# A change to a kernel

A Trainium2 kernel in raw Bass. Each change is traced through the code before it is run; then its result is given, and at the end why.

## The inputs

From the reference program:

~~~python
D_MODEL = 2048
BATCH = 1
SEQ = 256
DEPTH = 1
GRID_W = 64
N_META = 16
EPS = 1e-6
NEG_INF = -1e30
NA_HEADS = 8
NA_HEAD_DIM = 128
NA_WIN_ROWS = 8
NA_WIN_COLS = 16
NA_COL_BLOCK = 16
NA_KEY_COLS = NA_COL_BLOCK + NA_WIN_COLS
MLA_HEADS = 8
MLA_Q_RANK = 512
MLA_KV_RANK = 256
MLA_NOPE_DIM = 128
MLA_ROPE_DIM = 64
MLA_V_DIM = 128
MLA_QK_DIM = MLA_NOPE_DIM + MLA_ROPE_DIM
ROPE_THETA = 10000.0
Q_BLOCK = 128
D_FF = 5632
CONV_W = 3
NA_WIDTH = NA_HEADS * NA_HEAD_DIM
MLA_WIDTH = MLA_HEADS * MLA_V_DIM
D_MIX = NA_WIDTH + MLA_WIDTH
IN_COLS = 3 * NA_WIDTH + MLA_Q_RANK + MLA_KV_RANK + MLA_ROPE_DIM
IN_SPLITS = [NA_WIDTH, 2 * NA_WIDTH, 3 * NA_WIDTH, 3 * NA_WIDTH + MLA_Q_RANK, 3 * NA_WIDTH + MLA_Q_RANK + MLA_KV_RANK]
HEAD_DIM = 128
MOBA_HEADS = 8
MOBA_BLOCK = 256
MOBA_TOPK = 3
MOBA_Q_CHUNK = 32
SB_HEADS = 8
SB_Q_BLOCK = 128
POOL_WINDOWS = (2, 4, 8, 16)
POOL_GROUPS = len(POOL_WINDOWS)
POOL_GROUP = 256
POOL_WIDTH = POOL_GROUP * POOL_GROUPS
N_BRANCH = 3
def setup_inputs(seed=0):
    out = dict(first_inputs(seed))
    for name, value in second_inputs(seed + 1).items():
        if name != "x":
            out[name + "_2"] = value
    return out
def setup_inputs(seed=0):
    import zlib
    import numpy as np
    out = dict(_drawn_inputs(seed))
    spreads = {}
    factors = {'conv_b': 8.0,
     'norm_mix_2': 6.208,
     'norm_ffn_2': 17.829,
     'pool_scale_2': 8.0,
     'norm_final_2': 7.919,
     'rel_bias_2': 4.884}
    for name, (base, spread) in spreads.items():
        noise = np.random.default_rng([zlib.crc32(name.encode()), seed]).standard_normal(out[name].shape)
        drawn = base * np.exp(spread * noise) if base else spread * noise
        out[name] = __import__('jax').numpy.asarray(drawn.astype(out[name].dtype))
    for name, factor in factors.items():
        out[name] = (out[name] * factor).astype(out[name].dtype)
    return out
~~~

## The kernel

This version passes the check below. Parts that the changes do not touch are left out, as marked.

~~~python
from contextlib import ExitStack
import numpy as np
import concourse.bass as bass
from concourse import mybir
F32 = mybir.dt.float32
F32R = mybir.dt.float32r
ACT = mybir.ActivationFunctionType
ALU = mybir.AluOpType
AX_X = mybir.AxisListType.X
P = 128
D = 2048
DB = D // P
META = 16
SEQ = 256
L = META + SEQ
Q0 = META - 2
NQ = L - Q0
QT = 3
QR = NQ // QT
KR = -(-L // 3)
KR2 = L - 2 * KR
LN_EXP = "natural_log_exp_and_others"
HEADS = 8
EPS = 1e-6
NEG = -1e30
FF = 5632
FFB = FF // P
GRID = 64
ROWS = SEQ // GRID
RPR, RPW = 15, 2 * GRID - 1
ROPE = 64
CQB, CKVB = 4, 2
MLA_QK = 192
WINDOWS = (2, 4, 8, 16)
DISTS = 2 * SEQ - 1
COPIES = 32
BUCKETS = 32
GC = 512
CE = 1024
RING = 4
WARM = 7
AHEAD = 2
CD = DB // 2
CF = FFB // 2
CH = HEADS // 2
VEC_SIZES = dict(mix_g=DB, ffn_g=DB, conv_w=3 * FFB, conv_b=FFB, cq_g=CQB, ckv_g=CKVB, na_q_g=1,
                 na_k_g=1, q_nope_g=1, q_rope_g=1, k_nope_g=1, k_rope_g=1, out_g=DB, mix2_g=DB,
                 ffn2_g=DB, final_g=DB, pool_scale=HEADS)
VEC = {name: sum(list(VEC_SIZES.values())[:i]) for i, name in enumerate(VEC_SIZES)}
NVEC = sum(VEC_SIZES.values())
class At:
    def __init__(self, n=0, g=0):
        self.n, self.g = n, g
    def past(self, chunks, groups):
        return At(self.n + chunks, self.g + groups)
class Turn:
    def __init__(self, at, i, chunks, groups):
        assert chunks % RING == 0
        self.first, self.i, self.chunks, self.groups = at, i, chunks, groups
def chunks_behind(at, j=0):
    return at.n + j if isinstance(at, At) else at.i * at.chunks + (at.first.n + j)
def groups_behind(at, per, j=0):
    return at.g * per + j if isinstance(at, At) else at.i * (at.groups * per) + (at.first.g * per + j)
def shifted(at, chunks, groups):
    if isinstance(at, At):
        return at.past(chunks, groups)
    return Turn(at.first.past(chunks, groups), at.i, at.chunks, at.groups)
def slot_of(at, j):
    return (at.n + j if isinstance(at, At) else at.first.n + j) % RING
def loads_of_slot(at, j):
    if isinstance(at, At):
        return (at.n + j) // RING + 1
    return at.i * (at.chunks // RING) + ((at.first.n + j) // RING + 1)
def build(nc, hT, wts, vecs, ident, ones, tril, triu, cos_sin, rp, meta_b, na_mask, relT, onehot,
          neg, inv_count, out):
    NCH = wts.shape[0]
    dist_dram = nc.dram_tensor("distances", (COPIES, HEADS, DISTS + 1), F32, kind="Internal").ap()
    with ExitStack() as ctx:
        def sb(name, shape, dt=F32):
            return ctx.enter_context(nc.sbuf_tensor(name, shape, dt))
        def sem(name):
            return ctx.enter_context(nc.semaphore(name))
# ... lines 83 to 100 left out
        BIG = 90496
        arena = (nc.sbuf_usable_end - BIG) // 32 * 32
        assert nc.sbuf_base <= arena
        def at(name, offset, shape, dt=F32):
            return nc.alloc_sbuf_tensor_at(name, shape, dt, offset=arena + offset)
# ... lines 106 to 114 left out
        mixbh = at("mixbh", 65280, [P, HEADS, L], F32R)
        mixbl = at("mixbl", 47872, [P, HEADS, L], F32R)
# ... lines 117 to 129 left out
        oq = at("oq", T0, [P, 4, NQ])
# ... lines 131 to 158 left out
        SBN = 3 * P
# ... lines 160 to 174 left out
        acc = ctx.enter_context(nc.psum_tensor("acc", [P, 4, 512], F32))
        aux = ctx.enter_context(nc.psum_tensor("aux", [P, 4, 512], F32))
# ... lines 177 to 181 left out
        block_done = sem("block_done")
        bank_free = sem("bank_free")
# ... lines 184 to 201 left out
        STEPS = ("sqn", "sq", "sqa", "vc", "sums", "rs", "qk", "vtp", "vt", "scores", "sx", "exp", "p", "pt", "ptc", "ptd", "pv", "out", "done")
        S = {k: {s: sem(f"{k}_{s}") for s in STEPS} for k in ("na", "mla", "moba")}
        SB = {s: sem(f"sb_{s}") for s in ("copy", "z", "v", "zs", "ln", "sp", "cum", "u", "exp", "a", "pv", "out", "done")}
        class Att:
            def __init__(self, kind, rows, tiles, keys, key_rows, scale, sx, pt, vt, osq, small, ss):
                self.sx, self.pt, self.vt, self.osq, self.small, self.ss = sx, pt, vt, osq, small, ss
                self.kind, self.rows, self.tiles, self.keys, self.scale = kind, rows, tiles, keys, scale
                self.nq = rows * tiles
                self.kt = [(k // key_rows, k, min(key_rows, keys - k)) for k in range(0, keys, key_rows)]
                self.s = S[kind]
        NA = Att("na", QR, QT, L, KR, float(P) ** -0.5, sx_na, pt_na, vt_na, osq_na, small_na, ss_na)
        MLA = Att("mla", QR, QT, L, KR, float(MLA_QK) ** -0.5, sx, pt, vt, osq, small, ss)
        MOBA = Att("moba", P, SEQ // P, SEQ, P, float(P) ** -0.5, sx, pt, vt, osq, small, ss)
        AT_CQ = At()
        AT_CKV = AT_CQ.past(CD, 1)
        AT_QUP = AT_CKV.past(CD, 1)
        AT_KVUP = AT_QUP.past(6, 3)
        AT_QKV = AT_KVUP.past(4, 4)
        AT_OUTB = AT_QKV.past(6 * CD, 6)
        AT_OUTA = AT_OUTB.past(4 * CH, 4)
        AT_FFN = AT_OUTA.past(4 * CH, 4)
        AT_DOWN = AT_FFN.past(11 * 2 * CD, 22)
        AT_IN2 = AT_DOWN.past(4 * CF, 4)
        AT_IN2S = AT_IN2.past(6 * CD, 6)
        AT_MERGEA = AT_IN2S.past(8 * CD, 8)
        AT_POOL = AT_MERGEA.past(4 * (CD + CH), 8)
        AT_MERGE = AT_POOL.past(2, 2)
# ... lines 229 to 231 left out
        AT_END = AT_DOWN2.past(4 * CF, 4)
        assert nc.sbuf_base <= arena
        assert AT_END.n + RING == NCH
        NCONST = 3 * 16
        NA_DMAS = 7
        MOBA_LOADS = 2 * (P // COPIES) * 16
        def flat(ap):
            return ap.rearrange("p e n -> p (e n)")
# ... lines 240 to 242 left out
            def load(n, slot):
                sp.dma_start(raw[:, slot, :], wts[bass.ds(n, 1)].rearrange("c p f -> p (c f)"))\
                    .then_inc(raw_landed[slot], 16)
            sp.dma_start(vec[:], vecs).then_inc(vec_landed, 16)
            def load_h(q):
                sp.dma_start(h[:, 4 * q:4 * q + 4, :], hT[:, 4 * q:4 * q + 4, :]).then_inc(h_landed[q], 16)
# ... lines 249 to 269 left out
        def _(pool):
# ... lines 271 to 282 left out
            with pool.Fori(0, HEADS) as i:
# ... lines 284 to 296 left out
                pool.wait_ge(bias_landed, i * (16 * NA_DMAS) + 16 * NA_DMAS)
                pool.tensor_tensor(bias[0:QR], bias[0:QR], mask_s[0:QR], ALU.add).then_inc(bias_masked, 1)
            pool.wait_ge(dist_stored, 16)
            pool.wait_ge(chunk_used, AT_IN2.n + 1)
# ... lines 301 to 312 left out
            def then(ins):
                steps[0] += 1
                ins.then_inc(pool_step, 1)
                pool.wait_ge(pool_step, steps[0])
# ... lines 317 to 333 left out
        def _(act):
            def high_part(at, j):
                j += AHEAD
                act.wait_ge(raw_landed[slot_of(at, j)], loads_of_slot(at, j) * 16)
                if not (isinstance(at, At) and at.n + j < RING):
                    act.wait_ge(chunk_used, chunks_behind(at, j - RING + 1))
                act.activation(whi[:, slot_of(at, j), :], raw[:, slot_of(at, j), :], ACT.Copy).then_inc(hi_ready, 1)
            def high_parts(at, count, first=0):
                for j in range(first, count):
                    high_part(at, j)
            def inv_rms(dst, src, n_features, wait, wait_n, done):
                act.wait_ge(wait, wait_n)
                act.activation(dst, src, ACT.Ln, scale=1.0 / n_features, bias=eps_s[:, 0:1])
                act.drain()
                act.activation(dst, dst, ACT.Exp, scale=-0.5).then_inc(done, 1)
            def residual(at, b0, gain, cols, dst_cols, chunks, first=0, ahead=False):
                high_parts(at, chunks, first)
                if ahead:
                    high_part(shifted(at, chunks, 1), 0)
                for ob in range(4):
                    act.wait_ge(bank_free, groups_behind(at, 4, 4 + ob + 1))
                    if gain is not None:
                        act.activation(xh[:, bass.ds(b0 + ob, 1), dst_cols], h[:, bass.ds(b0 + ob, 1), cols],
                                       ACT.Copy, scale=vec[:, bass.ds(b0 + (VEC[gain] + ob), 1)])\
                            .then_inc(xh_ready, 1)
                n = cols.stop - cols.start
                act.activation(quad_b[:, :, 0:n], h[:, bass.ds(b0, 4), cols], ACT.Square).then_inc(sq_ready, 1)
            def exponentials(a, hd):
                act.wait_ge(a.s["sx"], hd + 1)
                src, scale = (aux, a.scale) if a is MLA else (a.sx, 1.0)
                for t in range(a.tiles):
                    last = act.activation(a.sx[0:a.rows, t, 0:a.keys], src[0:a.rows, t, 0:a.keys], ACT.Exp,
                                          bias=a.small[0:a.rows, 0, t:t + 1], scale=scale,
                                          accum_out=a.small[0:a.rows, 1, t:t + 1])
                last.then_inc(a.s["exp"], 1)
            def copy_transposed(a, hd):
                act.wait_ge(a.s["pt"], hd + 1)
                r = a.kt[0][2]
                act.activation(a.pt[0:r, 0:2, 0:a.nq], aux[0:r, 0:2, 0:a.nq], ACT.Copy).then_inc(a.s["ptc"], 1)
            def copy_values_transposed(a):
                act.activation(flat(a.vt[0:KR, 0:2, :]), aux[0:KR, 3, 0:2 * P], ACT.Copy)
                act.activation(a.vt[0:KR2, 2, :], aux[0:KR2, 3, 2 * P:3 * P], ACT.Copy).then_inc(a.s["vt"], 1)
            def outputs(a, hd, dst, gain):
                act.wait_ge(a.s["pv"], hd + 1)
                act.activation(flat(dst[:, bass.ds(hd, 1), 0:NQ]), aux[:, 3, 0:NQ], ACT.Copy,
                               scale=vec[:, bass.ds(hd + gain, 1)])
                act.activation(a.osq[:], aux[:, 3, 0:NQ], ACT.Square).then_inc(a.s["out"], 1)
            def mla_squares(hd):
                act.activation(sq2[:, 0, :], flat(qnope[:, bass.ds(hd, 1), :]), ACT.Square)
                act.activation(sq2[:, 1, :], flat(knope[:, bass.ds(hd, 1), :]), ACT.Square).then_inc(MLA.s["sqn"], 1)
                act.activation(vc[:], flat(vmla[:, bass.ds(hd, 1), :]), ACT.Copy)
            def mla_rope_squares(hd):
                act.activation(sqr[:], flat(qrope[:, bass.ds(hd, 1), :]), ACT.Square)
                act.activation(qg[:], flat(qrope[:, bass.ds(hd, 1), :]), ACT.Copy,
                               scale=vec[0:ROPE, VEC["q_rope_g"]:VEC["q_rope_g"] + 1]).then_inc(MLA.s["sq"], 1)
            def na_squares(hd):
                act.wait_ge(bank_free, 4 + 4 * (AT_QKV.g + 3 * (hd // 4) + 2))
                act.activation(sq2_na[:], qkv[:, 0:2 * HEADS, :].rearrange("p (s e) n -> p s e n", e=HEADS)
                               [:, :, hd, :], ACT.Square).then_inc(NA.s["sq"], 1)
            def na_values(hd):
                act.wait_ge(bank_free, 4 + 4 * (AT_QKV.g + 3 * (hd // 4) + 3))
                act.activation(vc_na[:], qkv[:, 2 * HEADS + hd, :], ACT.Copy).then_inc(NA.s["vc"], 1)
# ... lines 396 to 413 left out
            def latent(at, k0, blocks, gain, c0):
                act.wait_ge(bank_free, groups_behind(at, 4, 4 + 4))
                for k in range(blocks):
                    act.activation(lath[:, k0 + k, c0:L], quad_a[:, k, c0:L], ACT.Copy,
                                   scale=vec[:, gain + k:gain + k + 1])
                return act.activation(quad_b[:, 0:blocks, c0:L], quad_a[:, 0:blocks, c0:L], ACT.Square)
            high_parts(AT_CKV, 2)
            latent(AT_CQ, 0, CQB, VEC["cq_g"], Q0).then_inc(lat_hi, 1)
            high_parts(AT_CKV, 4, 2)
            inv_rms(rs_a[:, Q0:L], aux[:, 3, Q0:L], CQB * P, lat_sum, 1, lat_rs)
# ... lines 424 to 500 left out
            def norm_in_first_group(at, k, done=0):
                high_parts(at, CD - 1, done)
                inv_rms(rstd[:], aux[:, 3, 0:L], D, ss_sum, k, rs_ready)
                high_part(at, CD - 1)
            def ffn(start, turn0, k, before_silu):
                def turn(at, i, first):
                    norm_in_first_group(at, k, 1) if first else high_parts(at, CD)
                    high_parts(shifted(at, CD, 1), before_silu)
                    act.wait_ge(silu_in, i + (turn0 + 1))
                    act.activation(quad_b[:, :, 0:SEQ], quad_b[:, :, 0:SEQ], ACT.Silu).then_inc(silu_out, 1)
                    high_parts(shifted(at, CD, 1), CD, before_silu)
                    act.wait_ge(bank_free, groups_behind(at, 4, 4 + 8))
                    act.activation(acth[:, bass.ds(i * 4, 4), :], quad_a[:, :, 0:SEQ], ACT.Copy).then_inc(act_hi, 1)
                turn(start, 0, True)
                with act.Fori(1, 11) as i:
                    turn(Turn(start, i, 2 * CD, 2), i, False)
# ... lines 517 to 543 left out
            def gate(at):
                act.wait_ge(bank_free, groups_behind(at, 4, 4 + 4))
                act.activation(quad_a[:, :, 0:SEQ], quad_a[:, :, 0:SEQ], ACT.Sigmoid).then_inc(gate_out, 1)
# ... lines 547 to 601 left out
            def times_final_g(b):
                act.activation(h[:, b, META:L], h[:, b, META:L], ACT.Copy,
                               scale=vec[:, VEC["final_g"] + b:VEC["final_g"] + b + 1]).then_inc(hg_ready, 1)
# ... lines 605 to 619 left out
        def _(dve):
            def low_part(at, j):
                j += AHEAD
                dve.wait_ge(hi_ready, chunks_behind(at, j + 1))
                dve.tensor_tensor(wlo[:, slot_of(at, j), :], raw[:, slot_of(at, j), :],
                                  whi[:, slot_of(at, j), :].bitcast(F32), ALU.subtract).then_inc(lo_ready, 1)
            def low_parts(at, count, first=0):
                for j in range(first, count):
                    low_part(at, j)
            def wait_block(at, chunks, ob):
                if ob < 3:
                    dve.wait_ge(block_done, groups_behind(at, 3, ob + 1))
                else:
                    dve.wait_ge(chunk_used, chunks_behind(at, chunks))
            def times_rms(at, chunks, dst, cols, scale=None, rows=P):
                scale = rstd if scale is None else scale
                n = cols.stop - cols.start
                for ob in range(4):
                    wait_block(at, chunks, ob)
                    dve.tensor_tensor(dst(ob), acc[0:rows, ob, 0:n], scale[0:rows, cols], ALU.mult)\
                        .then_inc(bank_free, 1)
            def add_squares(n):
                for ob in range(4):
                    if ob:
                        dve.drain()
                    last = dve.tensor_tensor(ss[:, L - n:L], ss[:, L - n:L], quad_b[:, ob, 0:n], ALU.add)
                return last
            def residual(at, b0, chunks, gain, cols, dst_cols, xh0, sq0, scale=None, first=0, ahead=False):
                low_parts(at, chunks, first)
                n = cols.stop - cols.start
                for ob in range(4):
# ... lines 651 to 656 left out
                    hb = flat(h[:, bass.ds(b0 + ob, 1), cols])
                    dve.tensor_tensor(hb, src, hb, ALU.add).then_inc(bank_free, 1)
                if ahead:
                    low_part(shifted(at, chunks, 1), 0)
# ... lines 661 to 672 left out
            def scaled_scores(a, hd, bias=None, bias_ready=None):
                R, T, K = a.rows, a.tiles, a.keys
                dve.wait_ge(a.s["scores"], hd + 1)
                if bias is None:
                    dve.tensor_reduce(a.small[0:R, 3, 0:T], aux[0:R, 0:T, 0:K], AX_X, ALU.max, negate=True)
                    dve.drain()
                    dve.tensor_scalar(a.small[0:R, 0, 0:T], a.small[0:R, 3, 0:T], a.scale, None, ALU.mult)\
                        .then_inc(a.s["sx"], 1)
                    return
                dve.wait_ge(*bias_ready)
                dve.scalar_tensor_tensor(a.sx[0:R, 0:T, 0:K], aux[0:R, 0:T, 0:K], a.scale, bias[0:R, 0:T, 0:K],
                                         ALU.mult, ALU.add).then_inc(bias_free, 1)
                dve.drain()
                dve.tensor_reduce(a.small[0:R, 0, 0:T], a.sx[0:R, 0:T, 0:K], AX_X, ALU.max, negate=True)\
                    .then_inc(a.s["sx"], 1)
            def probabilities(a, hd):
                R, T, K = a.rows, a.tiles, a.keys
                dve.wait_ge(a.s["exp"], hd + 1)
                dve.reciprocal(a.small[0:R, 2, 0:T], a.small[0:R, 1, 0:T])
                dve.drain()
                for t in range(T):
                    last = dve.tensor_scalar(a.sx[0:R, t, 0:K], a.sx[0:R, t, 0:K], a.small[0:R, 2, t:t + 1], None,
                                             ALU.mult)
                last.then_inc(a.s["p"], 1)
            def copy_transposed(a, hd):
                dve.wait_ge(a.s["pt"], hd + 1)
                dve.tensor_copy(a.pt[0:KR2, 2, 0:a.nq], aux[0:KR2, 2, 0:a.nq]).then_inc(a.s["ptd"], 1)
            def outputs(a, hd, hi, lo, gain):
                dve.wait_ge(a.s["out"], hd + 1)
                dve.scalar_tensor_tensor(flat(lo[:, bass.ds(hd, 1), 0:NQ]), aux[:, 3, 0:NQ], vec[:, bass.ds(hd + gain, 1)],
                                         flat(hi[:, bass.ds(hd, 1), 0:NQ]).bitcast(F32), ALU.mult, ALU.subtract)
                dve.tensor_tensor(a.ss[:, Q0:L], a.ss[:, Q0:L], a.osq[:], ALU.add).then_inc(a.s["done"], 1)
            def rotated(dst, src):
                dve.drain()
                dve.tensor_tensor(dst[0:ROPE // 2], src[ROPE // 2:ROPE], sin_s[ROPE // 2:ROPE], ALU.mult)
                dve.tensor_tensor(dst[ROPE // 2:ROPE], src[0:ROPE // 2], sin_s[0:ROPE // 2], ALU.mult)
                dve.drain()
                dve.tensor_tensor(src, src, cos_s, ALU.mult)
                dve.drain()
                dve.tensor_tensor(dst, dst, src, ALU.add)
            def add_key_rope_squares(hd):
                dve.wait_ge(MLA.s["sqn"], hd + 1)
                dve.tensor_tensor(sq2[0:ROPE, 1, :], sq2[0:ROPE, 1, :], kpe_sq, ALU.add)
            def add_query_rope_squares(hd):
                dve.wait_ge(MLA.s["sq"], hd + 1)
                dve.tensor_tensor(sq2[0:ROPE, 0, :], sq2[0:ROPE, 0, :], sqr[:], ALU.add).then_inc(MLA.s["sqa"], 1)
            def mla_normed(hd):
                dve.wait_ge(MLA.s["rs"], hd + 1)
                dve.scalar_tensor_tensor(qn[:, 0:NQ], flat(qnope[:, bass.ds(hd, 1), Q0:L]),
                                         vec[:, VEC["q_nope_g"]:VEC["q_nope_g"] + 1], sq2[:, 0, Q0:L],
                                         ALU.mult, ALU.mult)
                dve.scalar_tensor_tensor(kn[:], flat(knope[:, bass.ds(hd, 1), :]),
                                         vec[:, VEC["k_nope_g"]:VEC["k_nope_g"] + 1], sq2[:, 1, :],
                                         ALU.mult, ALU.mult)
                dve.tensor_tensor(kr[:], kpe, sq2[0:ROPE, 1, :], ALU.mult)
                dve.drain()
                dve.tensor_tensor(qr[:, 0:NQ], sqr[:, Q0:L], sq2[0:ROPE, 0, Q0:L], ALU.mult)\
                    .then_inc(MLA.s["qk"], 1)
            def na_normed(hd):
                dve.wait_ge(NA.s["rs"], hd + 1)
                dve.scalar_tensor_tensor(qn_na[:, 0:NQ], qkv[:, hd, Q0:L],
                                         vec[:, VEC["na_q_g"]:VEC["na_q_g"] + 1], sq2_na[:, 0, Q0:L], ALU.mult, ALU.mult)
                dve.scalar_tensor_tensor(kn_na[:], qkv[:, HEADS + hd, :],
                                         vec[:, VEC["na_k_g"]:VEC["na_k_g"] + 1], sq2_na[:, 1, :], ALU.mult, ALU.mult)\
                    .then_inc(NA.s["qk"], 1)
            dve.memset(vc[:], 0.0).then_inc(warm_ready, 1)
            dve.memset(eps_s[:], EPS)
            dve.memset(ss[:], 0.0)
            for q in (qnope[:, :, 0:Q0], qrope[:, :, 0:Q0], qkv[:, 0:HEADS, 0:Q0]):
                dve.memset(q, 0.0)
            dve.drain()
            dve.sem_inc(bank_free, 4)
            dve.sem_inc(eps_ready, 1)
# ... lines 746 to 765 left out
            dve.wait_ge(rs_ready, 1)
            times_rms(AT_CQ, CD, lambda ob: quad_a[:, ob, Q0:L], slice(Q0, L))
            dve.memset(ss[:], 0.0)
            low_parts(AT_CKV, 2)
            dve.wait_ge(lat_hi, 1)
            for k in range(CQB):
                last = dve.scalar_tensor_tensor(latl[:, k, Q0:L], quad_a[:, k, Q0:L],
                                                vec[:, VEC["cq_g"] + k:VEC["cq_g"] + k + 1],
                                                lath[:, k, Q0:L].bitcast(F32), ALU.mult, ALU.subtract)
            last.then_inc(lat_ready, 1)
            low_parts(AT_CKV, CD, 2)
# ... lines 777 to 787 left out
            for g in range(3):
# ... lines 789 to 792 left out
                if g < 2:
                    times_rms(at, 2, lambda ob: qnope[:, 4 * g + ob, Q0:L], slice(Q0, L), rs_a)
                    continue
                for ob in range(4):
                    wait_block(at, 2, ob)
                    dve.tensor_tensor(qrope[:, 2 * ob, Q0:L], acc[0:ROPE, ob, 0:NQ], rs_a[0:ROPE, Q0:L], ALU.mult)
                    dve.tensor_tensor(qrope[:, 2 * ob + 1, Q0:L], acc[ROPE:P, ob, 0:NQ], rs_a[ROPE:P, Q0:L], ALU.mult)\
                        .then_inc(bank_free, 1)
            dve.wait_ge(consts_landed, NCONST)
# ... lines 802 to 808 left out
            dve.wait_ge(dist_sum, 1)
            dve.tensor_tensor(dist, aux[0:HEADS, 0, 0:DISTS + 1], neg_s[:], ALU.add).then_inc(dist_ready, 1)
            dve.memset(ss_na[:], 0.0)
            for j in range(6 * CD):
                hd, step = j // 6, j % 6
                na = hd - 4
                def evict_group():
                    if j % CD == CD - 1:
                        half, part = divmod(j // CD, 3)
                        c0 = 0 if part else Q0
                        times_rms(AT_QKV.past(j - CD + 1, j // CD), CD,
                                  lambda ob: qkv[:, part * HEADS + 4 * half + ob, c0:L], slice(c0, L))
                if step == 0:
                    add_key_rope_squares(hd)
                    if hd:
                        outputs(MLA, hd - 1, mixbh, mixbl, VEC["out_g"] + HEADS)
                    add_query_rope_squares(hd)
                    low_part(AT_QKV, j)
                    if na >= 0:
                        na_normed(na)
                elif step == 1:
                    rotated(sqr[:], qg[:])
                    low_part(AT_QKV, j)
                    evict_group()
                    mla_normed(hd)
                elif step == 2:
                    if na == 0:
                        dve.wait_ge(dist_stored, 16)
                    if na >= 0:
                        scaled_scores(NA, na, bias, (bias_masked, na + 1))
                    low_part(AT_QKV, j)
                elif step == 3:
                    if na >= 0:
                        probabilities(NA, na)
                    scaled_scores(MLA, hd)
                    low_part(AT_QKV, j)
                    evict_group()
                elif step == 4:
                    if na >= 0:
                        copy_transposed(NA, na)
                    probabilities(MLA, hd)
                    low_part(AT_QKV, j)
                else:
                    copy_transposed(MLA, hd)
                    if na >= 0:
                        outputs(NA, na, mixah, mixal, VEC["out_g"])
                    low_part(AT_QKV, j)
                    evict_group()
            for hd in range(4, HEADS):
                at = AT_OUTB.past((hd - 4) * CH, hd - 4)
                if hd == 4:
                    outputs(MLA, HEADS - 1, mixbh, mixbl, VEC["out_g"] + HEADS)
                    dve.drain()
                    dve.sem_inc(ss_ready, 1)
                else:
                    outputs(NA, hd - 1, mixah, mixal, VEC["out_g"])
                na_normed(hd)
                low_part(at, 0)
                scaled_scores(NA, hd, bias, (bias_masked, hd + 1))
                low_part(at, 1)
                probabilities(NA, hd)
                low_part(at, 2)
                copy_transposed(NA, hd)
                low_part(at, 3)
                if hd == 4:
                    dve.wait_ge(rs_ready, 2)
                    dve.memset(ss[:], 0.0)
                for ob in range(4):
                    wait_block(at, CH, ob)
                    dve.tensor_tensor(oq[:, ob, :], acc[:, ob, 0:NQ], rs_b[:, 0:NQ], ALU.mult).then_inc(bank_free, 1)
                dve.drain()
                hq = h[:, 4 * (hd - 4):4 * (hd - 3), Q0:L]
                dve.tensor_tensor(hq, hq, oq[:], ALU.add)
            outputs(NA, HEADS - 1, mixah, mixal, VEC["out_g"])
            dve.drain()
            dve.sem_inc(ss_ready, 1)
            low_parts(AT_OUTA, 2)
            dve.wait_ge(rs_ready, 3)
            residual(AT_OUTA, 0, CH, "ffn_g", slice(Q0, L), slice(Q0, L), lambda b: DB + b, 5, rs_a, 2, True)
            with dve.Fori(1, 4) as i:
                residual(Turn(AT_OUTA, i, CH, 1), i * 4, CH, "ffn_g", slice(Q0, L), slice(Q0, L),
                         lambda b: i * 4 + (DB + b), i + 5, rs_a, 1, True)
            dve.memset(quad_a[:, :, NQ:NQ + 1], 0.0)
            def ffn(start, turn0, k, conv):
                c0 = Q0 if conv else META
                nt = L - c0
                def turn(at, i, done=0):
                    low_parts(at, CD, done)
                    dve.wait_ge(rs_ready, k)
                    times_rms(at, CD, lambda ob: (quad_a if conv else quad_b)[:, ob, 0:nt], slice(c0, L))
                    dve.drain()
                    if conv:
                        for tap in range(3):
                            low_part(shifted(at, CD, 1), tap)
                            if tap:
                                dve.drain()
                            for ob in range(4):
                                w = vec[:, bass.ds(i * 4 + (VEC["conv_w"] + tap * FFB + ob), 1)]
                                src = quad_a[:, ob, 1 + tap:1 + tap + SEQ]
                                if tap == 0:
                                    last = dve.tensor_scalar(quad_b[:, ob, 0:SEQ], src, w,
                                                             vec[:, bass.ds(i * 4 + (VEC["conv_b"] + ob), 1)],
                                                             ALU.mult, ALU.add)
                                else:
                                    last = dve.scalar_tensor_tensor(quad_b[:, ob, 0:SEQ], src, w, quad_b[:, ob, 0:SEQ],
                                                                    ALU.mult, ALU.add)
                        last.then_inc(silu_in, 1)
                    else:
                        dve.sem_inc(silu_in, 1)
                    at = shifted(at, CD, 1)
                    low_parts(at, CD, 3 if conv else 0)
                    dve.wait_ge(silu_out, i + (turn0 + 1))
                    dve.tensor_tensor(quad_b[:, :, 0:SEQ], quad_b[:, :, 0:SEQ],
                                      rstd[:, META:L].unsqueeze(1).to_broadcast([P, 4, SEQ]), ALU.mult)
                    dve.drain()
                    for ob in range(4):
                        wait_block(at, CD, ob)
                        dve.tensor_tensor(quad_a[:, ob, 0:SEQ], acc[:, ob, 0:SEQ], quad_b[:, ob, 0:SEQ], ALU.mult)\
                            .then_inc(bank_free, 1)
                    dve.wait_ge(act_hi, i + (turn0 + 1))
# ... lines 929 to 947 left out
            with dve.Fori(0, HEADS) as i:
                at = Turn(AT_IN2S, i, CD, 1)
                for j in range(CD):
                    low_part(at, j)
                    if j == 0:
                        scaled_scores(MOBA, i, bias2, (bias_landed, i * MOBA_LOADS + (16 * NA_DMAS * HEADS + MOBA_LOADS)))
                    elif j == 2:
                        probabilities(MOBA, i)
                    elif j == 5:
                        dve.wait_ge(MOBA.s["out"], i + 1)
                        dve.tensor_tensor(flat(yal[:, bass.ds(i, 1), :]), aux[:, 3, 0:SEQ],
# ... lines 959 to 961 left out
            def gates(at):
                times_rms(at, CD, lambda ob: quad_a[:, ob, 0:SEQ], slice(META, L))
            def branch(at, i, gate_n, dst):
                dve.wait_ge(gate_out, gate_n)
                for ob in range(4):
                    wait_block(at, CH, ob)
                    dve.tensor_tensor(dst(ob), acc[:, ob, 0:SEQ], quad_a[:, ob, 0:SEQ], ALU.mult).then_inc(bank_free, 1)
            dve.wait_ge(tables_landed, 48)
            with dve.Fori(0, 4) as i:
                start = Turn(AT_MERGEA, i, CD + CH, 2)
                for j in range(CD + CH):
# ... lines 973 to 978 left out
                    if step == 0:
                        dve.wait_ge(SB["z"], hd + 1)
                        dve.tensor_scalar(sbz[:], aux[:, 0, 0:SBN], float(P) ** -0.5, None, ALU.mult).then_inc(SB["zs"], 1)
                    elif step == 1:
                        dve.wait_ge(SB["ln"], hd + 1)
                        dve.scalar_tensor_tensor(sbs[:], sbz[:], 0.0, sbl[:], ALU.max, ALU.add)
                        dve.drain()
                        for c in (0, 2 * P):
                            last = dve.tensor_tensor(sbs[:, c:c + P], sbs[:, c:c + P], triu_s[:], ALU.mult)
                        last.then_inc(SB["sp"], 1)
                        dve.scalar_tensor_tensor(sbz[:], sbz[:], 0.0, sbl[:], ALU.min, ALU.subtract)
                        dve.drain()
                    elif step == 3:
                        dve.wait_ge(SB["cum"], hd + 1)
                        dve.tensor_tensor(sbz[:], sbz[:], aux[:, 2, 0:SBN], ALU.subtract).then_inc(SB["u"], 1)
                    elif step == 4:
                        dve.wait_ge(SB["exp"], hd + 1)
                        for c in (0, 2 * P):
                            last = dve.tensor_tensor(sbl[:, c:c + P], sbl[:, c:c + P], triu_s[:], ALU.mult)
                        last.then_inc(SB["a"], 1)
                    elif step == 5:
                        dve.wait_ge(SB["out"], hd + 1)
                        dve.tensor_tensor(flat(ycl[:, bass.ds(hd, 1), :]), aux[:, 3, 0:SEQ],
# ... lines 1002 to 1011 left out
            with dve.Fori(0, 4) as i:
                for b in range(2):
# ... lines 1014 to 1018 left out
                    branch(at, i, i * 2 + (5 + b), lambda ob: quad_b[:, ob, 0:SEQ])
                    dve.drain()
                    mq4 = msum[:, bass.ds(i * 4, 4), :]
                    last = dve.tensor_tensor(mq4, mq4, quad_b[:, :, 0:SEQ], ALU.add)
                last.then_inc(m_sum, 1)
                low_part(shifted(at, CH, 1), 0)
# ... lines 1025 to 1027 left out
            with dve.Fori(0, 4) as i:
                residual(Turn(AT_OUT2, i, CD, 1), i * 4, CD, "ffn2_g", slice(META, L), slice(0, SEQ),
                         lambda b: i * 4 + (3 * DB + b), i + 13, None, 1, True)
            ffn(AT_FFN2, 11, 6, False)
            for k in range(4):
                residual(AT_DOWN2.past(k * CF, k), 4 * k, CF, None, slice(META, L), None, None, 17 + k if k < 3 else None)
            dve.wait_ge(rs_ready, 7)
            for q in range(4):
                dve.wait_ge(hg_ready, 4 * q + 4)
                hq = h[:, 4 * q:4 * q + 4, META:L]
                dve.tensor_tensor(hq, hq, rstd[:, META:L].unsqueeze(1).to_broadcast([P, 4, SEQ]), ALU.mult)\
                    .then_inc(out_ready, 1)
        @block.tensor
        def _(pe):
            def chunk(at, j, chunks, x_hi, x_lo, n, blocks=4, width=P, row=GC, per_chunk=2, halfway=None):
                slot = slot_of(at, j)
                pe.wait_ge(lo_ready, chunks_behind(at, j + 1))
                for ob in range(blocks):
                    if halfway and ob == 2:
                        halfway()
                    if j == 0:
                        pe.wait_ge(bank_free, groups_behind(at, 4, ob + 1))
                    w = ROPE if blocks < 4 and ob == blocks - 1 else width
                    dst = acc[0:w, ob, 0:n]
                    for t in range(per_chunk):
                        c = t * row + ob * width
                        hi, lo = whi[:, slot, c:c + w], wlo[:, slot, c:c + w]
                        kt = j * per_chunk + t
                        pe.matmul(dst, hi, x_hi(kt), start=kt == 0, stop=False)
                        pe.matmul(dst, hi, x_lo(kt), start=False, stop=False)
                        last = pe.matmul(dst, lo, x_hi(kt), start=False, stop=kt == chunks * per_chunk - 1)
                    if j == chunks - 1 and ob < blocks - 1:
                        last.then_inc(block_done, 1 if ob < blocks - 2 else 5 - blocks)
                last.then_inc(chunk_used, 1)
            def group(at, chunks, *args, waits={}, **kwargs):
                for j in range(chunks):
                    if j in waits:
                        pe.wait_ge(*waits[j])
                    chunk(at, j, chunks, *args, **kwargs)
            def token_sums(wait, n_wait, of=ss):
                pe.wait_ge(wait, n_wait)
                pe.matmul(aux[:, 3, 0:L], ones_s[:], of[:], start=True, stop=True).then_inc(ss_sum, 1)
            def norm_in_first_group(at, x_hi, x_lo, n, x0):
                for j in range(CD):
                    if j % 2 == 0:
                        pe.wait_ge(x_ready, x0 + j // 2 + 1)
                    chunk(at, j, CD, x_hi, x_lo, n)
                    if j == CD - 3:
                        token_sums(x_ready, x0 + 4)
            def transpose_probabilities(a, hd):
                pe.wait_ge(a.s["p"], hd + 1)
                for t in range(a.tiles):
                    for kt, k, nk in a.kt:
                        last = pe.transpose(aux[0:nk, kt, t * a.rows:(t + 1) * a.rows], a.sx[0:a.rows, t, k:k + nk],
                                            ident_s[0:a.rows, 0:a.rows])
                last.then_inc(a.s["pt"], 1)
            def weigh_values(a, hd):
                pe.wait_ge(a.s["ptc"], hd + 1)
                if len(a.kt) > 2:
                    pe.wait_ge(a.s["ptd"], hd + 1)
                for kt, k, nk in a.kt:
                    last = pe.matmul(aux[:, 3, 0:a.nq], a.vt[0:nk, kt, :], a.pt[0:nk, kt, 0:a.nq], start=kt == 0,
                                     stop=kt == len(a.kt) - 1)
                last.then_inc(a.s["pv"], 1)
            def transpose_values(src, tiles):
                for kt, k, nk in tiles:
                    last = pe.transpose(aux[0:nk, 3, kt * P:kt * P + P], src[:, k:k + nk], ident_s[:])
                return last
            def x1(t):
                return lambda kt: t[:, kt, :]
            def x2(t):
                return lambda kt: t[:, kt, 0:SEQ]
            def xq(t):
                return lambda kt: t[:, kt, 0:NQ]
            def xtail(t):
                return lambda kt: t[:, kt, Q0:L]
            def first_chunk(x_hi, x_lo, n):
                pe.wait_ge(hi_ready, 1)
# ... lines 1106 to 1120 left out
            for j in range(CD):
# ... lines 1122 to 1124 left out
                else:
                    chunk(AT_CQ, j, CD, xtail(xh), xtail(xl), NQ)
                if j == CD - 2:
                    pe.wait_ge(consts_landed, NCONST)
                    token_sums(sq_used, 4)
            for j in range(CD):
                chunk(AT_CKV, j, CD, x1(xh), x1(xl), L, blocks=3)
                if j == 3:
                    pe.wait_ge(lat_hi, 1)
                    pe.wait_ge(rs_ready, 1)
                    for k in range(CQB):
                        last = pe.matmul(aux[:, 3, Q0:L], ones_s[:], quad_b[:, k, Q0:L], start=k == 0, stop=k == CQB - 1)
                    last.then_inc(lat_sum, 1)
            pe.wait_ge(lat_ready, 1)
# ... lines 1139 to 1151 left out
            def mla_sums(hd):
                pe.wait_ge(MLA.s["sqa"], hd + 1)
                pe.wait_ge(MLA.s["done"], hd + 1)
                for k in range(2):
                    pe.matmul(aux[:, k, 0:L], ones_s[:], sq2[:, k, :], start=True, stop=True)
                transpose_values(vc, MLA.kt).then_inc(MLA.s["sums"], 1)
            def mla_scores(hd):
                pe.wait_ge(MLA.s["qk"], hd + 1)
                for t in range(QT):
                    pe.matmul(aux[0:QR, t, 0:L], qn[:, t * QR:(t + 1) * QR], kn[:], start=True, stop=False)
                for t in range(QT):
                    last = pe.matmul(aux[0:QR, t, 0:L], qr[:, t * QR:(t + 1) * QR], kr[:], start=False, stop=True)
                last.then_inc(MLA.s["scores"], 1)
            def na_sums(hd):
                pe.wait_ge(NA.s["sq"], hd + 1)
                for s in range(2):
                    last = pe.matmul(aux[:, s, 0:L], ones_s[:], sq2_na[:, s, :], start=True, stop=True)
                last.then_inc(NA.s["sums"], 1)
            def na_scores(hd):
                pe.wait_ge(NA.s["qk"], hd + 1)
                for t in range(QT):
                    last = pe.matmul(aux[0:QR, t, 0:L], qn_na[:, t * QR:(t + 1) * QR], kn_na[:], start=True, stop=True)
                last.then_inc(NA.s["scores"], 1)
            def na_values(hd):
                pe.wait_ge(NA.s["vc"], hd + 1)
                pe.wait_ge(NA.s["done"], hd + 1)
                transpose_values(vc_na, NA.kt).then_inc(NA.s["vtp"], 1)
            for j in range(6 * CD):
                if j // CD % 3 == 0:
                    chunk(AT_QKV.past(j // CD * CD, j // CD), j % CD, CD, xtail(xh), xtail(xl), NQ)
                else:
                    chunk(AT_QKV.past(j // CD * CD, j // CD), j % CD, CD, x1(xh), x1(xl), L)
                hd, step = j // 6, j % 6
                na = hd - 4
                if step == 0:
                    if na >= 0:
                        pe.wait_ge(NA.s["rs"], na + 1)
                    mla_sums(hd)
                elif step == 1 and na >= 0:
                    pe.wait_ge(MLA.s["rs"], hd + 1)
                    na_scores(na)
                    pe.wait_ge(MLA.s["vt"], hd + 1)
                    na_values(na)
                elif step == 2:
                    if na >= 0:
                        pe.wait_ge(NA.s["sx"], na + 1)
                    mla_scores(hd)
                elif step == 3 and na >= 0:
                    pe.wait_ge(MLA.s["exp"], hd + 1)
                    transpose_probabilities(NA, na)
                elif step == 4:
                    if na >= 0:
                        weigh_values(NA, na)
                    transpose_probabilities(MLA, hd)
                elif step == 5:
                    if na >= 0:
                        pe.wait_ge(NA.s["done"], na + 2)
                    weigh_values(MLA, hd)
                    if na >= -1:
                        na_sums(na + 1)
            for hd in range(4, HEADS):
                at = AT_OUTB.past((hd - 4) * CH, hd - 4)
                def finish_head():
                    weigh_values(NA, hd)
                    if hd + 1 < HEADS:
                        na_sums(hd + 1)
                for j in range(CH):
                    chunk(at, j, CH, xq(mixbh), xq(mixbl), NQ, halfway=finish_head if j == 3 else None)
                    if j == 0:
                        na_scores(hd)
                        pe.wait_ge(MLA.s["done"], HEADS + 1)
                    elif j == 1 and hd == 4:
                        token_sums(ss_ready, 1)
                    elif j == 2:
                        pe.wait_ge(rs_ready, 2)
                        na_values(hd)
                        transpose_probabilities(NA, hd)
            for j in range(CH):
                pe.wait_ge(NA.s["done"], 2 * j + 3)
                if j == 2:
                    token_sums(ss_ready, 2, ss_na)
                chunk(AT_OUTA, j, CH, xq(mixah), xq(mixal), NQ)
            with pe.Fori(1, 4) as i:
                group(Turn(AT_OUTA, i, CH, 1), CH, xq(mixah), xq(mixal), NQ)
            def ffn(start, c0, c1, n, x0):
                def turn(at, first):
                    xs = (lambda kt: xh[:, kt, c0:c0 + n], lambda kt: xl[:, kt, c0:c0 + n], n)
                    norm_in_first_group(at, *xs, x0) if first else group(at, CD, *xs)
                    group(shifted(at, CD, 1), CD, lambda kt: xh[:, kt, c1:c1 + SEQ], lambda kt: xl[:, kt, c1:c1 + SEQ],
                          SEQ)
                turn(start, True)
                with pe.Fori(1, 11) as i:
                    turn(Turn(start, i, 2 * CD, 2), False)
            def down(start, a0):
                for k in range(4):
                    group(start.past(k * CF, k), CF, x1(acth), x1(actl), SEQ,
                          waits={0: (act_ready, a0 + 10), CF - 2: (act_ready, a0 + 11)} if k == 0 else {})
            ffn(AT_FFN, Q0, META, NQ, 8)
            down(AT_DOWN, 0)
            norm_in_first_group(AT_IN2, x2(xh), x2(xl), SEQ, 12)
            with pe.Fori(1, 6) as i:
                group(Turn(AT_IN2, i, CD, 1), CD, x2(xh), x2(xl), SEQ)
            with pe.Fori(0, HEADS) as i:
                at = Turn(AT_IN2S, i, CD, 1)
                for j in range(CD):
                    chunk(at, j, CD, x2(xh), x2(xl), SEQ)
                    if j == 0:
                        pe.wait_ge(MOBA.s["qk"], i + 1)
                        pe.wait_ge(MOBA.s["done"], i + 1)
                        for t in range(2):
                            pe.matmul(aux[:, t, 0:SEQ], mq[:, 0, t * P:(t + 1) * P], mq[:, 1, :], start=True, stop=True)
                        transpose_values(mq[:, 2, :], MOBA.kt).then_inc(MOBA.s["scores"], 1)
                    elif j == 3:
                        transpose_probabilities(MOBA, i)
                    elif j == 5:
                        weigh_values(MOBA, i)
            pe.wait_ge(tables_landed, 48)
            pe.wait_ge(MOBA.s["done"], HEADS + 1)
            with pe.Fori(0, 4) as i:
                start = Turn(AT_MERGEA, i, CD + CH, 2)
                for j in range(CD + CH):
                    if j < CD:
                        chunk(start, j, CD, x2(xh), x2(xl), SEQ)
                    else:
                        chunk(shifted(start, CD, 1), j - CD, CH, x1(yah), x1(yal), SEQ)
                    hd, step = i * 2 + j // 6, j % 6
                    if step == 0:
# ... lines 1279 to 1285 left out
                        last.then_inc(SB["z"], 1)
                    elif step == 3:
                        pe.wait_ge(SB["sp"], hd + 1)
                        pe.matmul(aux[:, 2, 0:SEQ], tril_s[:], sbs[:, 0:SEQ], start=True, stop=False)
                        pe.matmul(aux[:, 2, P:SEQ], ones_s[:], sbs[:, SEQ:SBN], start=False, stop=True)
                        pe.matmul(aux[:, 2, SEQ:SBN], tril_s[:], sbs[:, SEQ:SBN], start=True, stop=True)\
                            .then_inc(SB["cum"], 1)
                    elif step == 5:
                        pe.wait_ge(SB["a"], hd + 1)
                        pe.wait_ge(SB["v"], hd + 1)
# ... lines 1296 to 1331 left out
def _blocks(a, n):
    return np.ascontiguousarray(np.asarray(a).reshape(n, P).T)
def _chunks(w, c0, c1, rows=2, width=GC):
    part = w[:, c0:c1]
    if c1 - c0 < width:
        part = np.concatenate([part, np.zeros((w.shape[0], width - (c1 - c0)), w.dtype)], axis=1)
    n = w.shape[0] // (rows * P)
    return part.reshape(n, rows, P, width).transpose(0, 2, 1, 3).reshape(n, P, rows * width)
def _layout(inputs):
# ... lines 1341 to 1343 left out
    stream = []
    def groups(w, lo=0, hi=None):
        for c in range(lo, w.shape[1] if hi is None else hi, GC):
            stream.append(_chunks(w, c, c + GC))
    w_in = one["w_in"]
# ... lines 1349 to 1387 left out
    def column(a, n=P):
        c = np.zeros((P, 1), np.float32)
        c[:n, 0] = a
        return c
# ... lines 1392 to 1411 left out
def _constants():
# ... lines 1413 to 1422 left out
    mask[2:, META:] = np.where(np.tile(seen, (ROWS, ROWS)), 0.0, NEG)
# ... lines 1424 to 1438 left out
_ARGS = ("hT", "wts", "vecs", "ident", "ones", "tril", "triu", "cos_sin", "rp", "meta_b", "na_mask", "relT",
         "onehot", "neg", "inv_count")
def kernel(**inputs):
# ... lines 1442 to 1446 left out
    for name in _ARGS:
        a = np.ascontiguousarray(given[name])
        arrays[f"in_{name}"] = a
        args.append(nc.dram_tensor(f"in_{name}", a.shape, F32, kind="ExternalInput").ap())
    out = nc.dram_tensor("out_T", (P, DB, SEQ), F32, kind="ExternalOutput").ap()
# ... lines 1452 to 1456 left out
~~~

## The check

Each version is built for the chip and then run in the instruction-level simulator with its race detector on. The run must end, and the outputs must be finite and agree with the reference within bounds. A version can fail by a data race, a semaphore race, a deadlock, NaN or inf, wrong values, a read of memory that it has not written, or a refusal by the build. The simulator fills memory that was never written with NaN and refuses most reads of bytes that still belong to an earlier tile. The race detector takes semaphore waits and drains, with what follows from them, as order. Queue order serves between TensorE's matmuls and transposes, except in the row-tile case below; on another engine it does not order a compute instruction's write after an earlier compute instruction's read, whatever the distance. It also counts as data races, when nothing orders them, two engines on one PSUM bank and 32-partition quadrant, reads included; two matmuls from different row tiles of one tiling mode into one bank and quadrant; and two Pool instructions in which different Q7 cores both read or both write the same 16 partitions, the cores being counted from each operand's start partition. A wait on an engine's compute instruction covers its earlier compute instructions. Most reads of SBUF or PSUM bytes last written under another tensor's name are refused, padding included.

## Change 1, to the kernel above

~~~diff
--- before.py
+++ after.py
@@ -854,15 +854,19 @@
                         outputs(NA, na, mixah, mixal, VEC["out_g"])
                     low_part(AT_QKV, j)
                     evict_group()
+            def add_to_h(hd):
+                hq = h[:, 4 * (hd - 4):4 * (hd - 3), Q0:L]
+                dve.tensor_tensor(hq, hq, oq[:], ALU.add)
             for hd in range(4, HEADS):
                 at = AT_OUTB.past((hd - 4) * CH, hd - 4)
                 if hd == 4:
                     outputs(MLA, HEADS - 1, mixbh, mixbl, VEC["out_g"] + HEADS)
                     dve.drain()
                     dve.sem_inc(ss_ready, 1)
-                else:
+                na_normed(hd)
+                if hd > 4:
                     outputs(NA, hd - 1, mixah, mixal, VEC["out_g"])
-                na_normed(hd)
+                    add_to_h(hd - 1)
                 low_part(at, 0)
                 scaled_scores(NA, hd, bias, (bias_masked, hd + 1))
                 low_part(at, 1)
@@ -876,10 +880,8 @@
                 for ob in range(4):
                     wait_block(at, CH, ob)
                     dve.tensor_tensor(oq[:, ob, :], acc[:, ob, 0:NQ], rs_b[:, 0:NQ], ALU.mult).then_inc(bank_free, 1)
-                dve.drain()
-                hq = h[:, 4 * (hd - 4):4 * (hd - 3), Q0:L]
-                dve.tensor_tensor(hq, hq, oq[:], ALU.add)
             outputs(NA, HEADS - 1, mixah, mixal, VEC["out_g"])
+            add_to_h(HEADS - 1)
             dve.drain()
             dve.sem_inc(ss_ready, 1)
             low_parts(AT_OUTA, 2)
@@ -1216,7 +1218,7 @@
                     if hd + 1 < HEADS:
                         na_sums(hd + 1)
                 for j in range(CH):
-                    chunk(at, j, CH, xq(mixbh), xq(mixbl), NQ, halfway=finish_head if j == 3 else None)
+                    chunk(at, j, CH, xq(mixbh), xq(mixbl), NQ)
                     if j == 0:
                         na_scores(hd)
                         pe.wait_ge(MLA.s["done"], HEADS + 1)
@@ -1226,6 +1228,8 @@
                         pe.wait_ge(rs_ready, 2)
                         na_values(hd)
                         transpose_probabilities(NA, hd)
+                    elif j == 3:
+                        finish_head()
             for j in range(CH):
                 pe.wait_ge(NA.s["done"], 2 * j + 3)
                 if j == 2:
~~~

### Trace

1. The diff, hunk by hunk.
   - DVE tail, hd 4..7: `add_to_h(hd)` is defined (reads `h`, `oq`; writes `h`). `na_normed(hd)` now precedes `outputs(NA, hd - 1, ...)`, which is followed by `add_to_h(hd - 1)` for hd > 4.
   - The `dve.drain()` and the h add after the four `oq` writes are removed. `add_to_h(HEADS - 1)` follows the last `outputs`.
   - PE: `halfway=finish_head` is dropped from the chunk call.
   - PE: `finish_head()` is called after chunk 3, touching aux banks 0, 1 and 3, `pv` and `sums`.

2. Indices of the delayed add. Trip hd=4 makes no add, trip 5 adds to h[0:4], trip 6 to h[4:8], trip 7 to h[8:12], and the tail call to h[12:16]. Each head is added once. At hd=4 no NA `outputs` is due: `outputs(NA, 3)` ran at j=47 of the QKV loop. Counts agree.

3. Can the later `finish_head` deadlock? Chunk 3 waits `lo_ready` at.n+4, produced by `low_part(at, 1)` because of AHEAD=2. DVE issues it before `probabilities`, and it needs nothing from `pv(hd)`. DVE `copy_transposed` waits for `pt`, which PE produces after chunk 2. Then `weigh_values` waits `ptc` and `ptd`. No cycle appears in the printed lines; the ACT side of this tail is left out.

4. Does `na_normed(hd)` before `outputs(hd - 1)` close a cycle? It waits `rs` hd+1. PE's `na_sums(hd)` sits in the previous `finish_head`, after `weigh_values(hd-1)`, and waits only for `sq`. Neither needs `done` from `outputs(hd-1)`. On the printed side this is free.

5. Aux bank 3. DVE `outputs(hd-1)` reads `aux[:, 3, 0:NQ]`, now after `qk` was raised. `na_scores(hd)` may overlap, but it writes banks 0..2. The next PE write to bank 3 is `na_values(hd)`, waiting `NA.s["done"]` hd+1. For hd=5 that is 6: the initial increment plus heads 0..4, so `outputs(NA, 4)` is included. `token_sums` in bank 3 occurs only at hd=4, after `ss_ready`. No collision there. For banks 0 and 1, `weigh_values` still waits both copies before `na_sums(hd+1)` writes.

6. `qn_na` and `kn_na` are rewritten after the `rs` wait, which follows PE's `na_sums(hd)`, later on PE than `na_scores(hd-1)`. The earlier reads are covered. Their operands are unchanged and legal.

7. Who orders the `oq` writes before `add_to_h`'s read? Trip hd=4 ends with four writes, `dve.tensor_tensor(oq[:, ob, :], ...).then_inc(bank_free, 1)`. Trip 5 then issues: wait `rs` >= 6, two `scalar_tensor_tensor`, wait `out` >= 5 (plus any initial count), two more operations, then the read of `oq[:]`. There is no drain. Could either wait cover the writes?
   - `rs` for head 5 stems from PE `na_sums(5)`, in trip 4's `finish_head`.
   - `out` for head 4 stems from `weigh_values(NA, 4)`, in the same place.
   - PE first waits for these `bank_free` increments at `if j == 0: pe.wait_ge(bank_free, ...)` of the next group's chunk 0, after both were issued.
   - The printed `na_squares` waits `bank_free` only for QKV groups, smaller counts.
   
   Both semaphores can therefore be full before DVE evicts `acc`. They say nothing about the `oq` writes.

8. Does DVE issue order close it instead? The Trainium skill's Vector page says the per-op DRAIN is not a visibility fence and that a same-engine read-after-write is unsafe without more. It also measures that one intervening op removed the stale read on silicon, and here four operations intervene. The check, however, takes waits and drains as order and grants queue order to TensorE. The kernel also drains across distance: `mla_normed` drains before reading `sqr` written several operations earlier, and step 1 of the merge drains after `sbz` although step 3 reads it. So the pair stays unordered for the detector.

9. The tail is the same: `oq` for hd=7, then `outputs(NA, 7)`, whose `out` wait again comes from a `finish_head` independent of the eviction, two operations, then `add_to_h(7)`. The drain comes only afterwards.

10. The reverse direction: trip 5's `oq` writes after `add_to_h(4)`'s read. Drains inside `scaled_scores(NA, hd, ...)` lie between, and `block_done` also follows `lo_ready` from a later `low_part`. That direction is ordered.

11. Weighing: indices, bank 3 and progress hold on the printed lines. The read of `oq` in `add_to_h(4)` is unordered with the writes on every schedule and is met first. The remaining doubt is whether the detector accepts DVE distance for a read after a write, or an unseen ACT wait covers it. The forecast is a data race on `oq`.

Verdict before the run: it fails with a data race (chance of passing: 17 in 100).

### Result

The version failed with a data race.

~~~text
RaceCondition: Single-core race (core 0)
READ(oq_72) without proper synchronization with prior op WRITE(oq_72) which is DVE instruction #401, but this READ is only synchronized with DVE instructions through #398.
Prior Instruction I-3878 : DVE TensorTensor wait:S[block_done]>=46 out=[dt.float32@oq_72_set:[[1032, 128], [1, 258]]] in=[dt.float32@acc_set:[[2048, 128], [1, 258]], dt.float32@rs_b_set:[[272, 128], [1, 258]]] op=AluOpType.mult  update:S[bank_free]++1
Current Instruction I-3891 : DVE TensorTensor out=[dt.float32@h_set+14:[[4352, 128], [272, 4], [1, 258]]] in=[dt.float32@h_set+14:[[4352, 128], [272, 4], [1, 258]], dt.float32@oq_72_set:[[1032, 128], [1, 1032]]] op=AluOpType.add 
~~~

## Trying a fix

Step 7 found it: WRITE #401 (I-3878) is an `oq` eviction with `bank_free`, and READ I-3891 is the add in `add_to_h`, ordered only through #398. Step 9's tail call has the same gap; a drain inside the helper closes both.

~~~diff
--- before.py
+++ after.py
@@ -856,4 +856,5 @@
                     evict_group()
             def add_to_h(hd):
+                dve.drain()
                 hq = h[:, 4 * (hd - 4):4 * (hd - 3), Q0:L]
                 dve.tensor_tensor(hq, hq, oq[:], ALU.add)
~~~

The drain precedes every delayed read of `oq`, so all four evictions are complete before the add, for heads 4 to 7. It changes no semaphore count and waits only for earlier DVE work, so it adds no cycle. Reuse of `oq` stays behind the drains in `scaled_scores`. The remaining risk is a second fault in the moved order, likely on the left-out ACT side or in memory sharing `oq`'s bytes. Chance of passing: 88 in 100.

The patched version passed the check.

The run confirms that the drain in `add_to_h` orders all the moved adds, the tail's too; the patched version was not run on a chip. It cures the fault and keeps every move of the change: `na_normed` first, the delayed add, and `finish_head` after chunk 3. What it gives up is an add free of a drain: it now also waits for `outputs`. The ACT risk was a guess at left-out lines.

## Why change 1 failed

The rule comes from the message and the stated check: waits and drains are order, vector queue order is not. Before the change, the `dve.drain()` between the four evictions and the add in the same trip gave that order. A wait replaces it only if its signal comes after the evictions.

On a chip, likely only the checker objects. The Vector page calls a same-engine read-after-write unsafe, but measured that one intervening op removed the stale read. Here four ops stand between in the loop and two in the tail. This version was not run on a chip.

The trace in hindsight. The forecast was right. Step 7 decided it by tracing both waits to `finish_head`, and step 8 rejected issue order for the detector. Recounted, these hold: `rs` >= 6 for trip 5, `done` 6 for `na_values(5)`, j=47 for `outputs(NA, 3)`, and `lo_ready` at.n+4 from `low_part(at, 1)`. The message settles step 11's doubts about vector distance and about an unseen ACT wait. The tail pair of step 9 is closed by the same drain in the patched version. Steps 3 and 4 could not see the ACT lines; the patched version, which keeps the same order, supports their finding of no deadlock.

To carry over. When a vector read is moved and the drain that followed its producer is removed, trace each intervening wait back to the last producer instruction it covers. A wait fed by an independent chain does not replace the drain for this check.
